# A change to a kernel

A Trainium2 kernel in raw Bass. Each change is traced through the code before it is run; then its result is given, and at the end why.

## The inputs

From the reference program:

~~~python
D_MODEL = 1024
BATCH = 1
SEQ = 2048
DEPTH = 1
CHUNK = 64
Q_BLOCK = 128
D_MIX = D_MODEL
D_ATTN = D_MIX // 2
D_RWKV = D_MIX - D_ATTN
DH_A = 64
DV_A = 2 * DH_A
H_A = D_ATTN // DV_A
ROT_DIM = DH_A // 4
ROPE_THETA = 500000.0
QK_NORM_EPS = 1e-6
SUBLN_EPS = 1e-5
RWKV_HEAD = 64
H_R = D_RWKV // RWKV_HEAD
DECAY_LORA = 64
AAA_LORA = 64
GATE_LORA = 128
LN_X_EPS = 64e-5
RWKV_COLS = 3 * D_RWKV + DECAY_LORA + AAA_LORA + GATE_LORA
D_IN = 3 * D_ATTN + RWKV_COLS
N_GROUPS = 4
EXPERTS_PER_GROUP = 8
N_EXPERTS = N_GROUPS * EXPERTS_PER_GROUP
TOP_K = 2
D_EXPERT = 512
MOE_BLOCK = 128
NORM_EPS = 1e-6
kernel_name = 'hymba_diffattn_rwkv7_hmoe_block'
_drawn_inputs = setup_inputs
def setup_inputs(seed: int = 0) -> dict:
    key = jax.random.key(seed)
    ks = iter(jax.random.split(key, 32))
    f32 = jnp.float32
    L = DEPTH
    nrm = lambda shape, sc: jax.random.normal(next(ks), shape, f32) * sc
    uni = lambda shape, lo, hi: jax.random.uniform(next(ks), shape, f32, lo, hi)
    return {
        'x': nrm((BATCH, SEQ, D_MODEL), 1.0),
        'ln1_g': 1.0 + nrm((L, D_MODEL), 0.02),
        'w_in': nrm((L, D_MODEL, D_IN), D_MODEL ** -0.5),
        'q_norm_g': 1.0 + nrm((L, DH_A), 0.02),
        'k_norm_g': 1.0 + nrm((L, DH_A), 0.02),
        'lambda_q1': nrm((L, DH_A), 0.1),
        'lambda_k1': nrm((L, DH_A), 0.1),
        'lambda_q2': nrm((L, DH_A), 0.1),
        'lambda_k2': nrm((L, DH_A), 0.1),
        'subln_g': 1.0 + nrm((L, DV_A), 0.02),
        'shift_mu': uni((L, RWKV_COLS), 0.0, 1.0),
        'w0': uni((L, D_RWKV), -6.5, -1.5),
        'w_lora_up': nrm((L, DECAY_LORA, D_RWKV), 0.1),
        'a0': nrm((L, D_RWKV), 0.1),
        'a_lora_up': nrm((L, AAA_LORA, D_RWKV), AAA_LORA ** -0.5),
        'g_lora_up': nrm((L, GATE_LORA, D_RWKV), GATE_LORA ** -0.5),
        'k_k': 0.85 + nrm((L, D_RWKV), 0.02),
        'k_a': 1.0 + nrm((L, D_RWKV), 0.02),
        'r_k': nrm((L, D_RWKV), 0.1),
        'ln_x_g': 1.0 + nrm((L, D_RWKV), 0.02),
        'ln_x_b': nrm((L, D_RWKV), 0.02),
        'w_out': nrm((L, D_MIX, D_MODEL), D_MIX ** -0.5),
        'ln2_g': 1.0 + nrm((L, D_MODEL), 0.02),
        'w_router_group': nrm((L, D_MODEL, N_GROUPS), D_MODEL ** -0.5),
        'b_router_group': nrm((L, N_GROUPS), 0.01),
        'w_router_expert': nrm((L, D_MODEL, N_EXPERTS), D_MODEL ** -0.5),
        'b_router_expert': nrm((L, N_EXPERTS), 0.01),
        'w_exp_gate': nrm((L, N_EXPERTS, D_MODEL, D_EXPERT), D_MODEL ** -0.5),
        'w_exp_up': nrm((L, N_EXPERTS, D_MODEL, D_EXPERT), D_MODEL ** -0.5),
        'w_exp_down': nrm((L, N_EXPERTS, D_EXPERT, D_MODEL), D_EXPERT ** -0.5),
    }
def setup_inputs(seed=0):
    import zlib
    import numpy as np
    out = dict(_drawn_inputs(seed))
    spreads = {}
    factors = {'k_norm_g': 8.992,
     'lambda_q1': 64.0,
     'w_lora_up': 2.739,
     'a0': 2.672,
     'k_k': 10.58,
     'k_a': 3.524,
     'ln_x_g': 9.498,
     'ln_x_b': 3.942,
     'b_router_group': 18.569,
     'b_router_expert': 13.527,
     'q_norm_g': 2.687,
     'lambda_k2': 3.045,
     'subln_g': 4.393,
     'ln2_g': 3.472}
    for name, (base, spread) in spreads.items():
        noise = np.random.default_rng([zlib.crc32(name.encode()), seed]).standard_normal(out[name].shape)
        drawn = base * np.exp(spread * noise) if base else spread * noise
        out[name] = __import__('jax').numpy.asarray(drawn.astype(out[name].dtype))
    for name, factor in factors.items():
        out[name] = (out[name] * factor).astype(out[name].dtype)
    return out
~~~

## The kernel

This version passes the check below. Parts that the changes do not touch are left out, as marked.

~~~python
from contextlib import ExitStack
import concourse.bass as bass
from concourse import mybir
import numpy as np
F32 = mybir.dt.float32
I32 = mybir.dt.int32
U32 = mybir.dt.uint32
ACT = mybir.ActivationFunctionType
ALU = mybir.AluOpType
AX = mybir.AxisListType.X
P = 128
D = 1024
S = 2048
KC = D // P
GT = 256
# ... lines 16 to 21 left out
NPAIR = 4
C = 64
# ... lines 24 to 31 left out
NB = 2 * S // BT + 2 * NE
# ... lines 33 to 43 left out
    def sb(self, name, shape, dt=F32):
        return self.ctx.enter_context(self.nc.sbuf_tensor(f"{self.tag}_{name}", shape, dt))
# ... lines 46 to 67 left out
for _p in range(NPAIR):
# ... lines 69 to 75 left out
for _p in range(NPAIR):
# ... lines 77 to 89 left out
def project(nc, io, dr, first_head):
    with ExitStack() as ctx:
# ... lines 92 to 96 left out
        ident = m.sb("ident", [P, P])
# ... lines 98 to 133 left out
        s_first = m.sem("first")
# ... lines 135 to 142 left out
        s_xs = m.sem("xs")
# ... lines 144 to 165 left out
        s_act = m.sem("act")
        s_dve = m.sem("dve")
# ... lines 168 to 183 left out
        def _(sp):
# ... lines 185 to 189 left out
            sp.dma_start(ident[:, :], io["c_ident"]).then_inc(s_first, 16)
# ... lines 191 to 242 left out
        def _(pe):
# ... lines 244 to 246 left out
            def transpose_x(g, t):
                pe.wait_ge(s_xs, XT * g + t + 1)
                pe.wait_ge(s_xnT, XT * g + t + 1)
                for k in range(KC):
                    ins = pe.transpose(tp[:, k, :], xt[:, t, k * P:(k + 1) * P], ident[:, :])
                ins.then_inc(s_tp, 1)
            def group(g, half):
                pe.wait_ge(s_xnT, XT * g + XT + 1)
                na = nd = 0
                for j, (kind, i) in enumerate(MAIN):
# ... lines 257 to 272 left out
                    for what, p in AUX_A[j]:
# ... lines 274 to 279 left out
                        elif what == "a":
                            pe.wait_ge(s_mixed, RT * g + 3)
                            lhs, rhs = loras[64:128, 0, cs], lo[64:128, 0, :]
                        elif what == "g":
                            pe.wait_ge(s_sig, g + 1)
                            lhs, rhs = loras[:, 1, cs], lot[:, 1, :]
                        elif what == "kk":
# ... lines 287 to 304 left out
        def _(act):
# ... lines 306 to 320 left out
            ch = Count(s_act, 0, XT)
# ... lines 322 to 326 left out
            with act.Fori(0, NG) as g:
                ch = Count(s_act, g + 1, XT)
                na = 0
                for j, (kind, i) in enumerate(MAIN):
# ... lines 331 to 334 left out
                    elif kind == "qk":
# ... lines 336 to 360 left out
                    for what, p in AUX_A[j]:
# ... lines 362 to 366 left out
                        elif what == "a":
                            ins = act.activation(za[:, 1, :], src, ACT.Tanh, bias=ncol[:, 4 + p:5 + p], scale=0.5)
                        elif what == "g":
                            act.wait_ge(o_g, 64 * g + 16 * p + 16)
                            ins = act.activation(gout[:, :], src, ACT.Copy)
                        elif what == "kk":
# ... lines 373 to 379 left out
        def _(dve):
# ... lines 381 to 398 left out
            def group(g, half):
                ch = Count(s_dve, g, 2 * RT - 14 + 4 * 7 + 8 * 3)
# ... lines 401 to 403 left out
                for j, (kind, i) in enumerate(MAIN):
# ... lines 405 to 428 left out
                    for what, p in AUX_A[j]:
                        ready = NA * g + ORDER_A.index((what, p)) + 3
                        if what == "kk":
# ... lines 432 to 442 left out
                            for x, left in enumerate((za[:, 1, :], kmod[:, :])):
                                at = 2 + (x if p < NPAIR // 2 else 1 - x)
# ... lines 445 to 508 left out
def attention_steps():
    steps = []
    for k in range(NU + LAG + 3):
# ... lines 512 to 526 left out
        if 0 <= k - LAG - 3 < NU:
            u = k - LAG - 3
            t, s = UNITS[u]
            steps += [("values", u)] + ([("out", t)] if u == last_unit(t) else [])
    return steps
def attend(nc, io, dr, keep):
    with ExitStack() as ctx:
# ... lines 534 to 537 left out
        ident = m.sb("ident", [P, P])
# ... lines 539 to 571 left out
        s_dve = m.sem("dve")
        block = ctx.enter_context(nc.Block())
        STEPS = attention_steps()
        def after(eng, sem, n):
# ... lines 576 to 578 left out
        def _(sp):
            def load(h):
                x = h % 2
                after(sp, s_sc, NU_H * (h - 1))
# ... lines 583 to 585 left out
                after(sp, s_pv, NU_H * (h - 1))
                sp.dma_start(vh[x][:, :, :], dr["v"][:, h * P:(h + 1) * P].rearrange("(t p) n -> p t n", p=P))\
                    .then_inc(s_ldv[x], 16)
            for dst, src in ((lams[:, :, :], io["lams"]), (mask[:, :, :], io["c_mask"]), (ident[:, :], io["c_ident"])):
# ... lines 590 to 594 left out
        def _(pe):
            pe.wait_ge(s_const, 48)
            for kind, u in STEPS:
                if kind == "scores":
# ... lines 599 to 602 left out
                    after(pe, s_exp, u - 1)
                    halves = [slice(64 * c, 64 * c + 64) for c in range(2)]
                    diag = s == i // 4
                    for c, rows in enumerate(halves):
                        ins = pe.matmul(sc[u % 2][:, c, 0:w], qT[h % 2][rows, i * P:(i + 1) * P],
                                        kT[h % 2][rows, s * SEG:s * SEG + w], start=True, stop=not diag)
                    if diag:
                        for c, rows in enumerate(halves):
                            ins = pe.matmul(sc[u % 2][:, c, w - C:w], mask[rows, 0, :], mask[rows, 1, C:],
                                            start=False, stop=True)
                    ins.then_inc(s_sc, 1)
                if kind == "turn":
                    pe.wait_ge(s_pd, u + 1)
                    after(pe, s_pt, u - 1)
                    for b in range(width(u) // P):
                        ins = pe.transpose(ptp[u % 2][:, b * P:(b + 1) * P],
                                           pd[:, u % 4, b * P:(b + 1) * P], ident[:, :])
                    ins.then_inc(s_tr, 1)
                if kind == "values":
# ... lines 622 to 626 left out
                    if s == 0:
                        after(pe, s_o, t - 1)
# ... lines 629 to 631 left out
                                        start=(n == 0), stop=(n == i))
                    ins.then_inc(s_pv, 1)
        @block.scalar
        def _(act):
            act.wait_ge(s_lam, 3)
            act.activation(lam[:, 2:4], lam[:, 0:2], ACT.Exp).then_inc(s_lam, 1)
            for kind, u in STEPS:
                if kind == "soft":
                    (t, s), w = UNITS[u], width(u)
                    act.wait_ge(s_mx, u + 1)
                    after(act, s_pd, u + 1 - RE)
                    for c in range(2):
                        ins = act.activation(e[:, u % RE, c, 0:w], sc[u % 2][:, c, 0:w], ACT.Exp,
                                             bias=nmx[:, t % RE, c, s:s + 1], accum_out=sums[:, t % RE, c, s:s + 1])
                    ins.then_inc(s_exp, 1)
                if kind == "maxima":
                    t = u
                    n = t % NT // 4 + 1
                    act.wait_ge(s_df, t + 1)
                    act.activation(f[:, t % RE, :, 0:n], f[:, t % RE, :, 0:n], ACT.Exp).then_inc(s_f, 1)
                if kind == "turn":
                    w = width(u)
                    act.wait_ge(s_tr, u + 1)
                    after(act, s_pv, u - 1)
                    act.activation(pt[:, u % 2, 0:w], ptp[u % 2][:, 0:w], ACT.Copy).then_inc(s_pt, 1)
        @block.gpsimd
        def _(pool):
            for kind, u in STEPS:
                if kind == "scale":
                    (t, s), w = UNITS[u], width(u)
                    pool.wait_ge(s_cf, t + 1)
                    after(pool, s_pd, u - 1)
                    pool.tensor_scalar(tt[:, u % 2, 0:w], e[:, u % RE, 1, 0:w], cf[:, t % RE, 1, s:s + 1], None,
                                       ALU.mult).then_inc(s_t, 1)
        @block.vector
        def _(dve):
            dve.wait_ge(s_const, 48)
            pairs = lams[:, :, :].rearrange("p (a b) n -> p a b n", b=2)
            dve.tensor_tensor(pairs[:, :, 0, :], pairs[:, :, 0, :], pairs[:, :, 1, :], ALU.mult).then_inc(s_lam, 2)
            dve.wait_ge(s_lam, 2)
            dve.tensor_reduce(lam[:, 0:2], pairs[:, :, 0, :], AX, ALU.add).then_inc(s_lam, 1)
            dve.wait_ge(s_lam, 4)
            dve.tensor_tensor(lam[:, 4:5], lam[:, 3:4], lam[:, 2:3], ALU.subtract).then_inc(s_lam, 1)
            dve.memset(sign[:, 0:1], 1.0)
            dve.wait_ge(s_lam, 5)
            dve.tensor_scalar(sign[:, 1:2], lam[:, 4:5], -LAMBDA_INIT, None, ALU.add).then_inc(s_sign, 1)
            dve.wait_ge(s_sign, 1)
            ch = Count(s_dve, 0, 5 * NT * H_A)
            for kind, u in STEPS:
                if kind == "soft":
                    (t, s), w = UNITS[u], width(u)
                    dve.wait_ge(s_sc, u + 1)
                    dve.tensor_reduce(nmx[:, t % RE, :, s], sc[u % 2][:, :, 0:w], AX, ALU.max, negate=True)\
                        .then_inc(s_mx, 1)
                if kind in ("maxima", "stats"):
                    t = u
                    n, r = t % NT // 4 + 1, t % RE
                    nm, den, rd, rs = (small[:, k, :] for k in range(4))
                if kind == "maxima":
                    dve.wait_ge(s_mx, last_unit(t) + 1)
                    link(dve, ch, dve.tensor_reduce(nm, nmx[:, r, :, 0:n], AX, ALU.min))
                    dve.tensor_tensor(f[:, r, :, 0:n], wide(nm, n), nmx[:, r, :, 0:n], ALU.subtract).then_inc(s_df, 1)
                if kind == "stats":
                    dve.wait_ge(s_f, t + 1)
                    link(dve, ch, dve.tensor_tensor(cf[:, r, :, 0:n], f[:, r, :, 0:n], sums[:, r, :, 0:n], ALU.mult))
                    link(dve, ch, dve.tensor_reduce(den, cf[:, r, :, 0:n], AX, ALU.add))
                    link(dve, ch, dve.reciprocal(rd, den))
                    link(dve, ch, dve.tensor_tensor(rs, rd, sign[:, :], ALU.mult))
                    dve.tensor_tensor(cf[:, r, :, 0:n], f[:, r, :, 0:n], wide(rs, n), ALU.mult).then_inc(s_cf, 1)
                    dve.wait_ge(s_cf, t + 1)
                if kind == "combine":
                    (t, s), w = UNITS[u], width(u)
                    dve.wait_ge(s_t, u + 1)
                    after(dve, s_tr, u - 3)
                    dve.scalar_tensor_tensor(pd[:, u % 4, 0:w], e[:, u % RE, 0, 0:w],
                                             cf[:, t % RE, 0, s:s + 1], tt[:, u % 2, 0:w], ALU.mult, ALU.add)\
                        .then_inc(s_pd, 1)
                if kind == "out":
                    t = u
                    dve.wait_ge(s_pv, last_unit(t) + 1)
# ... lines 712 to 723 stand in the diff
    return {key: n + 1 for n, key in enumerate(order)}
def recur(nc, io, dr, keep, ahead):
    with ExitStack() as ctx:
        m = Pool(nc, ctx, "rw")
        cin = [m.sb(f"cin{n}", [P, NPAIR, ROW]) for n in range(LOADS)]
        eye = m.sb("eye", [P, C])
        mgbk = m.sb("mgbk", [P, 2, 2 * C])
        mgl = m.sb("mgl", [P, 3, C])
        ident = m.sb("ident", [P, P])
# ... lines 733 to 739 stand in the diff
        state = [m.sb(f"state{n}", [P, NPAIR, C]) for n in range(2)]
        w4 = m.sb("w4", [P, NPAIR, 2, C])
        l8 = m.sb("l8", [P, NPAIR, C])
        q0, q1, q2, q3 = (m.sb(f"q{n}", [P, NPAIR, C]) for n in range(4))
        ty = [m.sb(f"ty{n}", [P, NPAIR, 2 * C]) for n in range(2)]
        sa0 = m.sb("sa0", [P, NPAIR, C])
        ds_ = m.sb("ds", [P, NPAIR, C])
        y = keep["y"]
        ps = [m.ps(f"ps{n}", [P, NPAIR, 4 * C]) for n in range(4)]
        s_const = m.sem("const")
        s_ld = [m.sem(f"ld{n}") for n in range(LOADS)]
        s_pe = m.sem("pe")
        s_act = m.sem("act")
        s_dve = m.sem("dve")
        s_init = m.sem("init")
        s_w0 = m.sem("w0_done")
        block = ctx.enter_context(nc.Block())
        on_pe, on_act, on_dve = counts(PE_TURN), counts(ACT_TURN), counts(DVE_TURN)
        HALVES = [slice(0, C), slice(C, P)]
        LO, HI, PAIR = slice(0, C), slice(C, 2 * C), slice(0, 2 * C)
        W0, PAIR2 = slice(2 * C, 3 * C), slice(2 * C, 4 * C)
        def live(c):
            return 0 <= c < NCH
        def first(p):
# ... lines 764 to 775 stand in the diff
            for dst, src in ((eye[:, :], io["c_eye"]), (mgbk[:, :, :], io["c_mgbk"]), (mgl[:, :, :], io["c_mgl"]),
                             (ident[:, :], io["c_ident"])):
                sp.dma_start(dst, src).then_inc(s_const, 16)
            for c in range(LOADS):
                sp.dma_start(cin[c][:, :, :], dr["chunks"][c]).then_inc(s_ld[c], 16)
            ahead(sp)
            for c in range(LOADS, NCH):
                sp.wait_ge(s_pe, on_pe["y1", c - LOADS])
                sp.wait_ge(s_dve, on_dve["st", c - LOADS])
                sp.dma_start(cin[c % LOADS][:, :, :], dr["chunks"][c]).then_inc(s_ld[c % LOADS], 16)
        @block.gpsimd
        def _(pool):
            for c in range(NCH):
                pool.wait_ge(s_dve, on_dve["gbk", c])
                for h in range(2):
                    rows = HALVES[h]
                    ins = pool.tensor_tensor(split(w2[c % 2][rows, :, W0]), g[c % RINGS["g"]][rows, :, 2 * h:2 * h + 2, LO],
                                             eye[rows, :].unsqueeze(1).unsqueeze(1).broadcast_to([C, 2, 2, C]), ALU.add)
                ins.then_inc(s_w0, 1)
        @block.tensor
        def _(pe):
            A, R, V = slice(0, C), slice(C, 2 * C), slice(4 * C, 5 * C)
# ... lines 798 to 808 stand in the diff
                return slice(2 * C, 3 * C) if p < 2 else slice(3 * C, 4 * C)
            def turn(k):
                S_, B_, A_, N_ = k, k + 1, k + 2, k + 3
                ba, bb, bc, bd = banks(k)
                xs, xa, xn = cin[S_ % LOADS], cin[A_ % LOADS], cin[N_ % LOADS]
                ga, gn, gs = (g[c % RINGS["g"]] for c in (A_, N_, S_))
                if live(S_):
# ... lines 816 to 860 stand in the diff
                    pe.wait_ge(s_w0, A_ + 1)
# ... lines 862 to 935 stand in the diff
            pe.wait_ge(s_const, 64)
            pe.wait_ge(s_init, 1)
            for k in range(-AHEAD, NCH):
                turn(k)
        @block.scalar
        def _(act):
            def copy(name, c, *pairs, after=None):
                act.wait_ge(s_pe, on_pe[after or name, c])
                for dst, src in pairs:
                    ins = act.activation(dst, src, ACT.Copy)
                ins.then_inc(s_act, 1)
            def turn(k):
                S_, B_, A_ = k, k + 1, k + 2
                ba, bb, bc, bd = banks(k)
# ... lines 950 to 973 stand in the diff
        def _(dve):
            def add(name, c, new, src, old):
                dve.wait_ge(s_pe, on_pe[name, c])
                dve.tensor_tensor(new[:, :, :], src, old[:, :, :], ALU.add).then_inc(s_dve, 1)
            def turn(k):
                S_, B_, A_, N_ = k, k + 1, k + 2, k + 3
                ba, bb, bc, bd = banks(k)
                if live(N_):
                    dve.wait_ge(s_pe, on_pe["gl", N_])
                    dve.tensor_tensor(gl[N_ % RINGS["gl"]][:, :, :, :], bb[:, :, LO].unsqueeze(2).broadcast_to([P, NPAIR, 3, C]),
                                      mgl[:, :, :].unsqueeze(1).broadcast_to([P, NPAIR, 3, C]), ALU.mult).then_inc(s_dve, 1)
                    dve.wait_ge(s_pe, on_pe["gbk", N_])
                    for r in range(2):
                        ins = dve.tensor_tensor(g[N_ % RINGS["g"]][:, r].rearrange("p (h q) n -> p h q n", h=2),
                                                whole(bd)[:, r].rearrange("p (h q) n -> p h q n", h=2),
                                                mgbk[:, :, :].unsqueeze(2).broadcast_to([P, 2, 2, 2 * C]), ALU.mult)
                    ins.then_inc(s_dve, 1)
                if live(S_):
                    low = HALVES[1]
                    dve.wait_ge(s_pe, on_pe["s2", S_])
                    dve.tensor_copy(sv[S_ % RINGS["sv"]][low, 2:4, :].rearrange("p q (r n) -> p r q n", r=2),
                                    split(ba[low, :, LO])).then_inc(s_dve, 1)
                if live(A_):
                    dve.wait_ge(s_pe, on_pe["r2", A_])
                    dve.tensor_tensor(q0[:, :, :], bd[:, :, HI], w2[A_ % 2][:, :, W0], ALU.add).then_inc(s_dve, 1)
# ... lines 999 to 1005 stand in the diff
                                      cin[S_ % LOADS][:, :, 5 * C:5 * C + 1].broadcast_to([P, NPAIR, C]), ALU.mult)\
                        .then_inc(s_dve, 1)
                if live(A_):
                    dve.wait_ge(s_dve, on_dve["r2", A_])
                    add("r3q", A_, q1, bd[:, :, LO], q0)
                    dve.wait_ge(s_dve, on_dve["r3q", A_])
                    add("r4", A_, q2, bd[:, :, LO], q1)
                if live(B_):
                    dve.wait_ge(s_dve, on_dve["r6", B_])
                    add("r8", B_, q5[B_ % 2], ba[:, :, LO], q3)
            dve.memset(state[0][:, :, :], 0.0).then_inc(s_init, 1)
            dve.wait_ge(s_const, 64)
            for k in range(-AHEAD, NCH):
                turn(k)
NEG = -1e30
class Early:
    def __init__(self, nc, io, dr, keep, ctx):
        m = Pool(nc, ctx, "me")
        self.dr, self.blank = dr, io["c_blank"]
        self.before = m.sb("before", [P, P])
        self.ones = m.sb("ones", [P, P])
        self.caps = m.sb("caps", [P, 2, NE])
        self.bnum = m.sb("bnum", [P, 2])
        self.w_out = keep["w_out"]
        self.w_rt = m.sb("w_rt", [P, KC, 4 + NE])
        self.b_rt = m.sb("b_rt", [P, 4 + NE])
        self.cols = keep["cols"]
        self.subln = m.sb("subln", [P, P])
        self.ident = keep["ident"]
        self.mean2 = m.sb("mean2", [P, P])
        self.giota = m.sb("giota", [P, NE])
        self.eiota = m.sb("eiota", [P, NE])
        self.bg = m.sb("bg", [P, 2, 2, NPAIR, GT])
        self.s_const, self.s_wout, self.s_blank = m.sem("const"), m.sem("wout"), m.sem("blank")
        self.s_bg = [m.sem(f"bg_ld{x}") for x in range(2)]
        self.consts = [(self.w_rt[:, :, :], io["w_rt"]),
                       (self.b_rt[:, :], io["b_rt"]), (self.cols[:, :], io["cols"]), (self.subln[:, :], io["subln"]),
                       (self.ident[:, :], io["c_ident"]), (self.mean2[:, :], io["c_mean2"]),
                       (self.giota[:, :], io["c_giota"]), (self.eiota[:, :], io["c_eiota"]),
                       (self.before[:, :], io["c_before"]), (self.ones[:, :], io["c_ones"]),
                       (self.caps[:, :, :], io["c_caps"]), (self.bnum[:, :], io["c_bnum"])]
        self.n_const = 16 * len(self.consts)
        self.w_v = io["w_out"][0].rearrange("(k p) n -> p k n", p=P)
    def load_bg(self, sp, T):
        for n, src in enumerate((self.dr["bonus"], self.dr["g"])):
            sp.dma_start(self.bg[:, T % 2, n], src[:, :, T * GT:(T + 1) * GT].rearrange("a p n -> p a n"))\
                .then_inc(self.s_bg[T % 2], 16)
    def ahead(self, sp):
        sp.dma_start(self.dr["table"].rearrange("(p n) w -> p (n w)", p=P), self.blank).then_inc(self.s_blank, 16)
        for dst, src in self.consts:
            sp.dma_start(dst, src).then_inc(self.s_const, 16)
        sp.dma_start(self.w_out[:, :, :], self.w_v).then_inc(self.s_wout, 16)
        for T in range(2):
            self.load_bg(sp, T)
class Weights:
    def __init__(self, nc, io, res, ctx):
        m = Pool(nc, ctx, "ew")
        self.io = io
        self.wgu = [res[:, c:c + 2 * KC * DE].rearrange("p (k a n) -> p k a n", k=KC, a=2) for c in (0, 2 * NT * DA)]
        self.wd = [res[:, 2 * KC * DE + x * 4 * D:2 * KC * DE + (x + 1) * 4 * D].rearrange("p (k n) -> p k n", n=D)
                   for x in range(2)]
        self.s_wi = [m.sem(f"wi{x}") for x in range(2)]
        self.s_wo = [m.sem(f"wo{x}") for x in range(2)]
    def gate_up(self, sp, e, x):
        for n, src in enumerate((self.io["w_exp_gate"], self.io["w_exp_up"])):
            sp.dma_start(self.wgu[x][:, :, n, :], src[0, e].rearrange("a (k p) n -> p (a k) n", p=P)).then_inc(self.s_wi[x], 16)
    def down(self, sp, e, x):
        sp.dma_start(self.wd[x], self.io["w_exp_down"][0, e].rearrange("a (k p) n -> p (a k) n", p=P)).then_inc(self.s_wo[x], 16)
def merge(nc, io, dr, keep, early, weights):
    with ExitStack() as ctx:
        m = Pool(nc, ctx, "mg")
        w_out, w_rt, b_rt, cols, subln, ident, mean2, giota, eiota, bg = (
            early.w_out, early.w_rt, early.b_rt, early.cols, early.subln, early.ident, early.mean2, early.giota,
            early.eiota, early.bg)
        s_const, s_wout, s_bg, N_CONST = early.s_const, early.s_wout, early.s_bg, early.n_const
        before, ones, caps, bnum = early.before, early.ones, early.caps, early.bnum
        y, o_all = keep["y"], keep["o"]
        rec, slot = keep["rec"], keep["slot"]
        eps = m.sb("eps", [P, 3])
        xin = m.sb("xin", [P, 2, XT, D])
# ... lines 1086 to 1089 left out
        mix = m.sb("mix", [P, 2, 2 * NPAIR, GT])
# ... lines 1091 to 1164 left out
        def _(sp):
# ... lines 1166 to 1168 left out
            def turn(i, x, prep, mean, main, late):
# ... lines 1170 to 1181 left out
                for t in range(XT):
                    rows = bass.ds(T * GT + t * P, P)
                    sp.wait_ge(s_h, 2 * T + t + 2)
                    sp.dma_start(io["out"][0, rows, :], hb[:, t, :]).then_inc(o_h[t], 16)
# ... lines 1186 to 1188 left out
                    sp.dma_start(dr["hn"][rows, :], hn[:, t, :]).then_inc(o_hn[t], 16)
# ... lines 1190 to 1217 left out
        def _(pe):
            def project_tile(i, x, t, between=None):
                T = 2 * i + x
                tok = slice(t * P, (t + 1) * P)
# ... lines 1222 to 1225 left out
                for n in range(2):
                    for k in range(KC):
# ... lines 1228 to 1231 left out
                        ins = pe.matmul(po[:, n, :], mix[:, x, k, tok], w_out[:, k, 512 * n:512 * n + 512],
                                        start=(k == 0), stop=(k == KC - 1))
                ins.then_inc(s_proj, 1)
            def transpose_h(tile, t):
                pe.wait_ge(s_hn, tile + 1)
                for k in range(KC):
                    ins = pe.transpose(ph[:, k, :], hn[:, t, k * P:(k + 1) * P], ident[:, :])
# ... lines 1239 to 1255 left out
            def transpose_o(i, x, t, first):
# ... lines 1257 to 1259 left out
                if not (first and t == 0):
                    pe.wait_ge(s_oTc, tile)
                for h in range(H_A):
                    ins = pe.transpose(pt[:, h * P:(h + 1) * P], tile_o(n, z, t)[:, h * P:(h + 1) * P], ident[:, :])
# ... lines 1264 to 1268 left out
            def turn(i, x, prep, mean, main, late):
# ... lines 1270 to 1285 left out
                elif late:
# ... lines 1287 to 1357 left out
        def _(dve):
# ... lines 1359 to 1440 left out
            def turn(i, x, prep, mean, main, late):
# ... lines 1442 to 1483 left out
                elif late:
# ... lines 1485 to 1492 left out
                if prep:
                    for p in range(NPAIR):
# ... lines 1495 to 1499 left out
                    dve.tensor_tensor(mix[:, z, NPAIR:, :], yf, bg[:, z, 1], ALU.mult).then_inc(s_mix, 1)
# ... lines 1501 to 1517 left out
def experts(nc, io, dr, keep, weights):
    with ExitStack() as ctx:
        m = Pool(nc, ctx, "ex")
        wgu, wd, s_wi, s_wo = weights.wgu, weights.wd, weights.s_wi, weights.s_wo
        ident, cols = keep["ident"], keep["cols"]
# ... lines 1523 to 1527 left out
        rows = m.sb("rows", [P, 2 * P], U32)
# ... lines 1529 to 1543 left out
        py = m.ps("py", [P, 512])
# ... lines 1545 to 1570 left out
        def blocks_of(eng, v):
            n = eng.value_load(keep["blocks"][0:1, 0, bass.ds(v, 1)], min_val=2, max_val=S // BT + 1)
            first = eng.value_load(keep["blocks"][0:1, 1, bass.ds(v, 1)], min_val=0, max_val=NB - 2)
            return n, first
        def below(b, top):
            return nc.s_assert_within(b, 0, top, skip_runtime_bounds_check_because="the experts' blocks add up to at most NB")
        @block.sync
        def _(sp):
            def refill(i, q):
                n, first = blocks_of(sp, 4 * i + q - 2)
                sp.wait_ge(s_pgu, first + n)
                weights.gate_up(sp, bass.ds(EPG * q + i, 1), q % 2)
                sp.wait_ge(s_py, first + n)
# ... lines 1584 to 1593 left out
        def _(pool):
# ... lines 1595 to 1597 left out
            def next_x(b):
                pool.wait_ge(s_x, 16 * b + 16)
                pool.sem_inc(s_apart, 1)
                pool.tensor_copy(idx[:, :], rows[:, bass.ds(b + 2, 1)]).then_inc(s_idx, 1)
# ... lines 1602 to 1606 left out
            def rows_acc(b, x):
                pool.tensor_copy(ida[:, :], rows[:, bass.ds(b, 1)]).then_inc(s_ida, 1)
# ... lines 1609 to 1612 left out
            def scatter(b, x):
                pool.wait_ge(o_y, 16 * b + 32)
                pool.sem_inc(s_apart, 1)
                pool.tensor_copy(idy[:, :], rows[:, bass.ds(b, 1)]).then_inc(s_idy, 1)
# ... lines 1617 to 1626 left out
            for b, (to, sem) in enumerate(((xf, s_xf), (xb, s_x))):
                pool.indirect_dma_start(to[:, :], None, hn2, bass.IndirectOffsetOnAxis(rows[:, b:b + 1], 0),
# ... lines 1629 to 1650 left out
        def _(pe):
            def transpose_x(x=xb):
                for k in range(4):
                    ins = pe.transpose(px[:, k, :], x[:, k * P:(k + 1) * P], ident[:, :])
# ... lines 1655 to 1662 left out
            def transpose_h(b):
                pe.wait_ge(s_hh, b + 1)
                pe.wait_ge(s_hT, b + 1)
                for part in range(2):
                    ins = pe.transpose(phT[:, part * P:(part + 1) * P], hh[:, part * P:(part + 1) * P], ident[:, :])
# ... lines 1668 to 1686 left out
            def rest(i, x, n, first):
                with pe.Fori(0, n - 1) as j:
                    body(below(first + j + 1, NB - 1), x, below(first + j, NB - 1), i, x)
            def turn(i, x, n, first):
                pe.wait_ge(s_wi[1 - x], 32 * (i + x) + 32)
                pe.sem_inc(s_apart_pe, 1)
                body(below(first + n, NB - 1), 1 - x, below(first + n - 1, NB - 1), i, x)
            for n in range(2):
                pe.wait_ge(s_te, n + 1)
                pe.transpose(ptab[:, n, 0, 0:P], te[:, n].rearrange("p h t -> p (h t)"), ident[:, :]).then_inc(s_pte, 1)
                pe.wait_ge(s_tg, n + 1)
                pe.transpose(ptab[:, n, 1, 0:P], tg[:, n].rearrange("p h t -> p (h t)"), ident[:, :]).then_inc(s_ptg, 1)
# ... lines 1699 to 1705 left out
            with pe.Fori(0, NE // 2 - 1) as i:
                for x in range(2):
                    n, first = blocks_of(pe, 2 * i + x)
                    rest(i, x, n, first)
                    turn(i, x, n, first)
            i = NE // 2 - 1
            n, first = blocks_of(pe, 2 * i)
            rest(i, 0, n, first)
            turn(i, 0, n, first)
            n, first = blocks_of(pe, 2 * i + 1)
            rest(i, 1, n, first)
            last = below(first + n - 1, NB - 1)
# ... lines 1718 to 1745 left out
        def _(dve):
# ... lines 1747 to 1756 left out
            def add(b, x, turn):
                dve.wait_ge(s_py, b + 1)
                dve.wait_ge(s_acc[x], 16 * turn + 16)
                dve.wait_ge(o_y, 16 * b + 16)
                dve.scalar_tensor_tensor(yb[x][:, :], py[:, :], gates[:, bass.ds(b, 1)], acc[x][:, :],
                                         ALU.mult, ALU.add).then_inc(s_yb, 1)
# ... lines 1763 to 1772 left out
            for n in range(2):
                dve.wait_ge(s_pte, n + 1)
                dve.tensor_copy(rows[:, n * P:(n + 1) * P], ptab[:, n, 0, 0:P]).then_inc(s_rows, 1)
# ... lines 1776 to 1787 left out
def build(nc, io, out):
    def scratch(name, shape, dt=F32):
        return nc.dram_tensor(name, shape, dt).ap()
    dr = {
        "qk": scratch("qk_s", [8, P, S]), "v": scratch("v_s", [S, DA]),
        "chunks": scratch("chunks_s", [NCH, P, NPAIR, ROW]),
        "hn": scratch("hn_s", [S, D]), "table": scratch("table_s", [TABLE, 2]), "spare": scratch("spare_s", [2, P, 1]),
        "bonus": scratch("bonus_s", [NPAIR, P, S]), "g": scratch("g_s", [NPAIR, P, S]),
    }
    io["out"] = out
    with ExitStack() as ctx:
# ... lines 1799 to 1808 left out
        keep["ident"], keep["cols"] = m.sb("ident", [P, P]), m.sb("cols", [P, PC_N])
# ... lines 1810 to 1822 left out
def constants():
# ... lines 1824 to 1833 left out
    ones2 = np.kron(np.eye(2), np.ones((64, 64))).astype(np.float32)
# ... lines 1835 to 1847 left out
    return {"c_ident": np.eye(P, dtype=np.float32), "c_ones2": ones2, "c_cosin": cosin,
# ... lines 1849 to 1872 left out
    both = np.concatenate([np.asarray(inputs["w_router_group"])[0], np.asarray(inputs["w_router_expert"])[0]], 1)
    arrays["w_rt"] = np.ascontiguousarray(both.reshape(KC, P, 4 + NE).transpose(1, 0, 2))
    both = np.concatenate([np.asarray(inputs["b_router_group"])[0], np.asarray(inputs["b_router_expert"])[0]])
# ... lines 1876 to 1887 left out
~~~

## The check

Each version is built for the chip and then run in the instruction-level simulator with its race detector on. The run must end, and the outputs must be finite and agree with the reference within bounds. A version can fail by a data race, a semaphore race, a deadlock, NaN or inf, wrong values, a read of memory that it has not written, or a refusal by the build. The simulator fills memory that was never written with NaN and refuses most reads of bytes that still belong to an earlier tile.

## Change 1, to the kernel above

~~~diff
--- before.py
+++ after.py
@@ -712,12 +712,12 @@
                     h, i = t // NT, t % NT
                     dve.tensor_copy(keep["o"][:, i, h * P:(h + 1) * P], op[t % 2][:, 0:P]).then_inc(s_o, 1)
             ch.end("attend, VectorE")
-PE_TURN = (("s1", 0), ("gl", 3), ("r1", 2), ("gbk", 3), ("s2", 0), ("r5", 1), ("r2", 2), ("s3", 0), ("r6", 1), ("tok", 2),
+PE_TURN = (("s1", 0), ("gl", 3), ("r5", 1), ("gbk", 3), ("bk", 2), ("r1", 2), ("s2", 0), ("r2", 2), ("s3", 0), ("v", 2), ("r6", 1),
            ("r3q", 2), ("r3l", 2), ("r7", 1), ("y1", 0), ("r4", 2), ("y2", 0), ("r8", 1), ("s0", 1))
-ACT_TURN = (("s1", 0), ("r1", 2), ("sa", 0), ("r5", 1), ("r2", 2), ("tok", 2), ("r3l", 2), ("r7", 1), ("y", 0))
+ACT_TURN = (("s1", 0), ("r5", 1), ("bk", 2), ("r1", 2), ("sa", 0), ("r2", 2), ("v", 2), ("r3l", 2), ("r7", 1), ("y", 0))
 DVE_TURN = (("gl", 3), ("gbk", 3), ("sa", 0), ("r2", 2), ("s3", 0), ("r6", 1), ("st", 0), ("r3q", 2), ("r4", 2), ("r8", 1))
 AHEAD = 3
-RINGS = {"gl": 3, "g": 4, "tbk": 2, "sv": 3}
+RINGS = {"gl": 3, "g": 4, "tbk": 3, "sv": 3}
 LOADS = 5
 def counts(turn):
     order = [(name, k + ahead) for k in range(-AHEAD, NCH) for name, ahead in turn if 0 <= k + ahead < NCH]
@@ -733,7 +733,7 @@
         gl = [m.sb(f"gl{n}", [P, NPAIR, 3, C]) for n in range(RINGS["gl"])]
         old = keep["first_head"].rearrange("p a s -> p (a s)").rearrange("p (n r q c) -> p n r q c", n=4, r=2, q=NPAIR)
         g = [old[:, n] for n in range(RINGS["g"])]
-        tbk = [m.sb(f"tbk{n}", [P, NPAIR, 2 * C]) for n in range(RINGS["tbk"])]
+        tbk = [m.sb(f"tbk{n}", [P, 2, NPAIR, C]) for n in range(RINGS["tbk"])]
         sv = [m.sb(f"sv{n}", [P, NPAIR, 2 * C]) for n in range(RINGS["sv"])]
         w2 = [m.sb(f"w2{n}", [P, NPAIR, 3 * C]) for n in range(2)]
         q5 = [m.sb(f"q5{n}", [P, NPAIR, C]) for n in range(2)]
@@ -764,12 +764,16 @@
             return p % 2 == 0
         def whole(couple):
             return couple.rearrange("p a n -> p (a n)").rearrange("p (r q n) -> p r q n", r=2, q=NPAIR)
+        def keys(couple):
+            return couple.rearrange("p (r a) n -> p r (a n)", r=2)[:, :, 0:NPAIR * C]
+        def values(couple, rows):
+            return couple[rows, 1::2, 0:2 * C]
         def split(ap):
             return ap.rearrange("p (r q) n -> p r q n", r=2)
         def banks(k):
             a, b, c, d = 0, 1, 2, 3
             for _ in range(k + AHEAD):
-                a, b, c, d = d, a, c, b
+                a, b, c, d = d, a, b, c
             return ps[a], ps[b], ps[c], ps[d]
         @block.sync
         def _(sp):
@@ -798,11 +802,12 @@
             AR, BK = slice(0, 2 * C), slice(2 * C, 4 * C)
             def product(out, lhs, rhs, start=True, stop=True):
                 return pe.matmul(out, lhs, rhs, start=start, stop=stop)
-            def heads():
-                for q in range(2):
-                    for p in (q, q + 2):
-                        for r in range(2):
-                            yield p, r, HALVES[r], HALVES[p // 2], HALVES[1 - p // 2], 2 * r + p % 2
+            def head(p, r):
+                return p, r, HALVES[r], HALVES[p // 2], HALVES[1 - p // 2], 2 * r + p % 2
+            def by_features():
+                return [head(q + 2 * h, r) for q in range(2) for h in range(2) for r in range(2)]
+            def by_tokens():
+                return [head(q + 2 * h, r) for q in range(2) for r in range(2) for h in range(2)]
             def features(r):
                 return slice(r * C, (r + 1) * C)
             def b_of(p):
@@ -816,45 +821,57 @@
                     if S_ > 0:
                         pe.wait_ge(s_dve, on_dve["st", S_ - 1])
                     pe.wait_ge(s_pe, on_pe["s0", S_])
-                    for p, r, f, t, u, j in heads():
+                    for p, r, f, t, u, j in by_features():
                         ins = product(ba[t, j, LO], xs[f, p, A], state[S_ % 2][f, p, :], False, not first(p))
                     ins.then_inc(s_pe, 1)
                 if live(N_):
                     pe.wait_ge(s_ld[N_ % LOADS], 16 * (N_ // LOADS) + 16)
                     if live(k):
                         pe.wait_ge(s_dve, on_dve["r8", k])
-                    for p, r, f, t, u, j in heads():
+                    for p, r, f, t, u, j in by_features():
                         ins = product(bb[t, j, LO], xn[f, p, A], xn[f, p, b_of(p)])
                     ins.then_inc(s_pe, 1)
-                if live(A_):
-                    pe.wait_ge(s_dve, on_dve["gbk", A_])
+                if live(B_):
+                    pe.wait_ge(s_dve, on_dve["r4", B_])
                     if live(k - 1):
                         pe.wait_ge(s_act, on_act["y", k - 1])
                     elif live(k + 1):
-                        pe.wait_ge(s_act, on_act["tok", k + 1])
-                    l = gl[A_ % RINGS["gl"]]
-                    for p, r, f, t, u, j in heads():
-                        product(bc[t, j, HI], l[t, j, 0, :], ga[t, r, p, LO])
-                        ins = product(bc[t, j, LO], ga[t, r, p, LO], l[t, j, 0, :])
+                        pe.wait_ge(s_act, on_act["v", k + 1])
+                    l = gl[B_ % RINGS["gl"]]
+                    for p, r, f, t, u, j in by_features():
+                        product(bc[f, p, LO], q2[t, j, :], eye[t, :])
+                        ins = product(bc[f, p, HI], l[t, j, 1, :], q2[t, j, :])
                     ins.then_inc(s_pe, 1)
                 if live(N_):
-                    for p, r, f, t, u, j in heads():
+                    for p, r, f, t, u, j in by_features():
                         ins = product(whole(bd)[:, r, p, :], xn[f, p, BK], xn[f, p, AR])
+                    ins.then_inc(s_pe, 1)
+                if live(A_):
+                    if live(N_):
+                        pe.wait_ge(s_dve, on_dve["gl", N_])
+                    else:
+                        pe.wait_ge(s_dve, on_dve["r8", S_])
+                    for p, r, f, t, u, j in by_features():
+                        ins = product(keys(bb)[:, r, p * C:(p + 1) * C], xa[f, p, BK], eye[f, :])
+                    ins.then_inc(s_pe, 1)
+                    pe.wait_ge(s_dve, on_dve["gbk", A_])
+                    if live(B_):
+                        pe.wait_ge(s_act, on_act["r5", B_])
+                    l = gl[A_ % RINGS["gl"]]
+                    for q in range(2):
+                        for r in range(2):
+                            for h in range(2):
+                                p, r, f, t, u, j = head(q + 2 * h, r)
+                                product(bc[t, j, HI], l[t, j, 0, :], ga[t, r, p, LO])
+                            for h in range(2):
+                                p, r, f, t, u, j = head(q + 2 * h, r)
+                                ins = product(bc[t, j, LO], ga[t, r, p, LO], l[t, j, 0, :])
                     ins.then_inc(s_pe, 1)
                 if live(S_):
                     pe.wait_ge(s_dve, on_dve["r8", S_])
                     pe.wait_ge(s_act, on_act["s1", S_])
-                    for p, r, f, t, u, j in heads():
+                    for p, r, f, t, u, j in by_tokens():
                         ins = product(ba[t, j, LO], q5[S_ % 2][t, j, :], sa0[t, j, :])
-                    ins.then_inc(s_pe, 1)
-                if live(B_):
-                    pe.wait_ge(s_dve, on_dve["r4", B_])
-                    if live(N_):
-                        pe.wait_ge(s_dve, on_dve["gl", N_])
-                    l = gl[B_ % RINGS["gl"]]
-                    for p, r, f, t, u, j in heads():
-                        product(bb[f, p, LO], q2[t, j, :], eye[t, :])
-                        ins = product(bb[f, p, HI], l[t, j, 1, :], q2[t, j, :])
                     ins.then_inc(s_pe, 1)
                 if live(A_):
                     pe.wait_ge(s_act, on_act["r1", A_])
@@ -862,74 +879,79 @@
                     if live(N_):
                         pe.wait_ge(s_dve, on_dve["gbk", N_])
                     w = w2[A_ % 2]
-                    for p, r, f, t, u, j in heads():
-                        product(bd[t, j, 0:2 * C], w[t, j, 0:C], w[t, j, C:3 * C])
-                        ins = product(bd[t, j, 2 * C:3 * C], w[t, j, C:2 * C], w[t, j, 0:C])
+                    for q in range(2):
+                        for r in range(2):
+                            for h in range(2):
+                                p, r, f, t, u, j = head(q + 2 * h, r)
+                                product(bd[t, j, 0:2 * C], w[t, j, 0:C], w[t, j, C:3 * C])
+                            for h in range(2):
+                                p, r, f, t, u, j = head(q + 2 * h, r)
+                                ins = product(bd[t, j, 2 * C:3 * C], w[t, j, C:2 * C], w[t, j, 0:C])
                     ins.then_inc(s_pe, 1)
                 if live(S_):
                     pe.wait_ge(s_act, on_act["sa", S_])
                     pe.wait_ge(s_dve, on_dve["sa", S_])
-                    for p, r, f, t, u, j in heads():
-                        ins = product(ba[f, p, LO], tbk[S_ % RINGS["tbk"]][:, p, features(r)], sv[S_ % RINGS["sv"]][:, p, features(r)])
+                    for p, r, f, t, u, j in by_features():
+                        ins = product(ba[f, p, LO], tbk[S_ % RINGS["tbk"]][:, r, p, :], sv[S_ % RINGS["sv"]][:, p, features(r)])
+                    ins.then_inc(s_pe, 1)
+                if live(A_):
+                    for p in (0, 2, 1, 3):
+                        u = HALVES[1 - p // 2]
+                        ins = product(values(bb, u)[:, p % 2, :], xa[:, p, V], ident[:, :])
                     ins.then_inc(s_pe, 1)
                 if live(B_):
                     pe.wait_ge(s_act, on_act["r5", B_])
-                    for p, r, f, t, u, j in heads():
-                        ins = product(bb[t, j, LO], ty[0][f, p, LO], ty[0][f, p, HI])
+                    if live(A_):
+                        pe.wait_ge(s_act, on_act["r1", A_])
+                    for p, r, f, t, u, j in by_features():
+                        ins = product(bc[t, j, LO], ty[0][f, p, LO], ty[0][f, p, HI])
                     ins.then_inc(s_pe, 1)
                 if live(A_):
-                    for p in (0, 2, 1, 3):
-                        product(bc[HALVES[1 - p // 2], p, PAIR2], xa[:, p, V], ident[:, :])
-                    for p in range(NPAIR):
-                        ins = product(bc[:, p, PAIR], xa[:, p, BK], ident[:, :])
-                    ins.then_inc(s_pe, 1)
                     pe.wait_ge(s_dve, on_dve["r2", A_])
                     pe.wait_ge(s_act, on_act["r2", A_])
-                    for p, r, f, t, u, j in heads():
+                    for p, r, f, t, u, j in by_tokens():
                         ins = product(bd[t, j, LO], w4[t, j, 1, :], q0[t, j, :])
                     ins.then_inc(s_pe, 1)
                     if live(S_):
                         pe.wait_ge(s_dve, on_dve["s3", S_])
-                    for p, r, f, t, u, j in heads():
+                    for p, r, f, t, u, j in by_tokens():
                         ins = product(ba[t, j, LO], w4[t, j, 0, :], w4[t, j, 1, :])
                     ins.then_inc(s_pe, 1)
                 if live(B_):
                     pe.wait_ge(s_dve, on_dve["r6", B_])
                     l = gl[B_ % RINGS["gl"]]
-                    for p, r, f, t, u, j in heads():
-                        product(bb[f, p, LO], q3[t, j, :], eye[t, :])
-                        ins = product(bb[f, p, HI], l[t, j, 2, :], q3[t, j, :])
+                    for p, r, f, t, u, j in by_features():
+                        product(bc[f, p, LO], q3[t, j, :], eye[t, :])
+                        ins = product(bc[f, p, HI], l[t, j, 2, :], q3[t, j, :])
                     ins.then_inc(s_pe, 1)
                 if live(S_):
                     if live(A_):
-                        pe.wait_ge(s_act, on_act["tok", A_])
-                    elif live(k - 1):
-                        pe.wait_ge(s_act, on_act["y", k - 1])
-                    for p, r, f, t, u, j in heads():
-                        ins = product(bc[f, p, LO], state[S_ % 2][f, p, :], xs[f, p, R], first(p), False)
+                        pe.wait_ge(s_act, on_act["v", A_])
+                    for p, r, f, t, u, j in by_features():
+                        ins = product(bb[f, p, LO], state[S_ % 2][f, p, :], xs[f, p, R], first(p), False)
                     ins.then_inc(s_pe, 1)
                 if live(A_):
                     pe.wait_ge(s_dve, on_dve["r3q", A_])
                     pe.wait_ge(s_act, on_act["r3l", A_])
-                    for p, r, f, t, u, j in heads():
+                    for p, r, f, t, u, j in by_tokens():
                         ins = product(bd[t, j, LO], l8[t, j, :], q1[t, j, :])
                     ins.then_inc(s_pe, 1)
                 if live(S_):
                     pe.wait_ge(s_pe, on_pe["y1", S_])
-                    for p, r, f, t, u, j in heads():
-                        ins = product(bc[f, p, LO], sv[S_ % RINGS["sv"]][:, p, features(r)], gs[:, r, p, HI], False, not first(p))
+                    for p, r, f, t, u, j in by_features():
+                        ins = product(bb[f, p, LO], sv[S_ % RINGS["sv"]][:, p, features(r)], gs[:, r, p, HI], False, not first(p))
                     ins.then_inc(s_pe, 1)
                 if live(B_):
                     pe.wait_ge(s_act, on_act["r7", B_])
                     if not live(A_) and live(S_):
                         pe.wait_ge(s_dve, on_dve["s3", S_])
-                    for p, r, f, t, u, j in heads():
+                    for p, r, f, t, u, j in by_features():
                         ins = product(ba[t, j, LO], ty[1][f, p, LO], ty[1][f, p, HI])
                     ins.then_inc(s_pe, 1)
-                    pe.wait_ge(s_act, on_act["tok", B_])
+                    pe.wait_ge(s_act, on_act["v", B_])
                     if live(A_):
                         pe.wait_ge(s_dve, on_dve["r4", A_])
-                    for p, r, f, t, u, j in heads():
+                    for p, r, f, t, u, j in by_tokens():
                         ins = product(bd[t, j, LO], g[B_ % RINGS["g"]][u, r, p, LO], sv[B_ % RINGS["sv"]][u, p, features(r)],
                                       first(p), False)
                     ins.then_inc(s_pe, 1)
@@ -950,24 +972,24 @@
                 top, low = HALVES
                 if live(S_):
                     copy("s1", S_, (sa0[:, :, :], ba[:, :, LO]))
+                if live(B_):
+                    copy("r5", B_, (ty[0][:, :, :], bc[:, :, PAIR]))
                 if live(A_):
+                    copy("bk", A_, (tbk[A_ % RINGS["tbk"]].rearrange("p r a n -> p r (a n)"), keys(bb)))
                     copy("r1", A_, (w2[A_ % 2][:, :, PAIR], bc[:, :, PAIR]))
                 if live(S_):
                     copy("sa", S_, (sv[S_ % RINGS["sv"]][top, 0:2, :].rearrange("p q (r n) -> p r q n", r=2),
                                     split(ba[top, :, LO])), after="s2")
-                if live(B_):
-                    copy("r5", B_, (ty[0][:, :, :], bb[:, :, PAIR]))
                 if live(A_):
                     act.wait_ge(s_dve, on_dve["r2", A_])
                     copy("r2", A_, (w4[:, :, :, :], bd.rearrange("p a (x y n) -> p a x y n", x=2, y=2)[:, :, :, 0, :]))
                     v = sv[A_ % RINGS["sv"]]
-                    copy("tok", A_, (v[low, 0:2, :], bc[low, 0:2, PAIR2]), (v[top, 2:4, :], bc[top, 2:4, PAIR2]),
-                         (tbk[A_ % RINGS["tbk"]][:, :, :], bc[:, :, PAIR]))
+                    copy("v", A_, (v[low, 0:2, :], values(bb, low)), (v[top, 2:4, :], values(bb, top)))
                     copy("r3l", A_, (l8[:, :, :], ba[:, :, LO]))
                 if live(B_):
-                    copy("r7", B_, (ty[1][:, :, :], bb[:, :, PAIR]))
+                    copy("r7", B_, (ty[1][:, :, :], bc[:, :, PAIR]))
                 if live(S_):
-                    copy("y", S_, (y[:, :, S_ * C:(S_ + 1) * C], bc[:, :, LO]), after="y2")
+                    copy("y", S_, (y[:, :, S_ * C:(S_ + 1) * C], bb[:, :, LO]), after="y2")
             for k in range(-AHEAD, NCH):
                 turn(k)
         @block.vector
@@ -999,7 +1021,7 @@
                 if live(S_):
                     add("s3", S_, ds_, ba[:, :, LO], state[S_ % 2])
                 if live(B_):
-                    add("r6", B_, q3, bb[:, :, LO], q2)
+                    add("r6", B_, q3, bc[:, :, LO], q2)
                 if live(S_):
                     dve.wait_ge(s_dve, on_dve["s3", S_])
                     dve.tensor_tensor(state[1 - S_ % 2][:, :, :], ds_[:, :, :],
~~~

### Trace

1. Hunks in order.
 - Turn tables: PE gets `("r5",1)` before gbk, new `("bk",2)`, and `v` in place of `tok`; ACT likewise. `RINGS["tbk"]` goes 2 to 3.
 - `tbk` shape becomes [P, 2, NPAIR, C].
 - `keys` and `values` views are added, and `banks` rotates `d, a, b, c`.
 - `heads` splits into `by_features` and `by_tokens`.
 - PE: r5, r6, r7 move to `bc`; y moves to `bb`; bk and v go to `bb`; r1 gets a wait on act r5; r2 is regrouped; the `elif` before y1 goes.
 - ACT: r5 earlier, bk new, v without tbk, r7 from `bc`, y from `bb`.
 - DVE: r6 reads `bc`.

2. Tables against code. PE emits s1, gl, r5, gbk, bk, r1, s2, r2, s3, v, r6, r3q, r3l, r7, y1, r4, y2, r8, s0, which equals `PE_TURN`. ACT emits s1, r5, bk, r1, sa, r2, v, r3l, r7, y, which equals `ACT_TURN`. The DVE order is untouched. Each name has one increment per live chunk, so `counts` values match. Every printed `"tok"` lookup is replaced.

3. Rotation. Each `ps` is 4*256*4 = 4096 bytes, two banks, rows 0-1 and rows 2-3. From turn k to k+1: d becomes a, a becomes b, b becomes c, c becomes d. s0 for B is put in `bd`, and s1 for the same chunk adds in the next `ba`: the same tensor. s0 opens with `first(p)` for p = 0 and 2, and `by_tokens` also issues q = 0 first, so p = 1 and 3 find cleared bits. No PE write to that tensor lies between s0 and s1. The sum holds.

4. `bb` at turn k was `ba` at k-1. Does gl overwrite an unread r8 or r3l result? `pe.wait_ge(s_dve, on_dve["r8", k])` covers r8; s3 and r3l readers were waited on before r8. At k = -1 that wait is absent, yet turn -2 wrote r3l of chunk 0 there. The r4 of turn -2 already had `pe.wait_ge(s_act, on_act["r3l", A_])`, so the tensor is free.

5. `keys(bb)` is [P, 2, 512] cut to 256: row 0 columns 0-255 for r = 0, row 2 for r = 1. It overlaps gl's LO columns. The wait `on_dve["gl", N_]` precedes it; for the last turns the wait is r8 of S, the last reader of the old `ba`. Operands: lhsT `xa[f, p, BK]` is 64 by 128, rhs `eye[f, :]` is 64 by 64, output 128 by 64. `eye[t, :]` already serves as the identity on both halves. Row tile r writes bank r, so two row tiles never meet in one bank here.

6. v writes rows 1 and 3, columns 0-127, the same banks ACT reads for bk. Is there a wait on act bk before v? None directly, but r2 precedes v with `pe.wait_ge(s_act, on_act["r1", A_])`, and ACT does bk before r1. The Trainium skill's PSUM page calls the ScalarE queue strict FIFO, and the count of r1 exceeds that of bk. No bank conflict. The slots: p = 0, 1 go to low rows 1, 3; p = 2, 3 to top; ACT copies `values(bb, low)` [64, 2, 128] into `v[low, 0:2, :]`, in agreement.

7. y1 writes `bb` LO over keys and values. `on_act["v", A_]` covers both. With A not live, k = NCH-2 and NCH-1, the removed `elif` guarded y of k-1, which now lies in `bc`. `bb` is then the old `ba`, whose r8 was waited for at s2 by `on_dve["r8", S_]`. Nothing is lost with that wait. Between y1 and y2 only r4 is issued, to `bd`, so no start disturbs the open sum.

8. `bc` at k was `bb` at k-1. r5 waits for act y of k-1, or v of k+1 (k = 0: v of 1; k = -1: v of 0). At k = -2 there is no r5, and r1 waits for dve gbk of 0, after gl of 0 on VectorE. Then r1 waits act r5, r6 waits act r5 and act r1, r7 waits dve r6. Each reuse has its reader ahead of it.

9. `bd` at k was `bc` at k-1, last read by act r7 of chunk k. gbk issues after gl's wait on dve r8 of k; that r8 needed pe r8, which waited act r7. At k = -1 the old content is r1 of 0; r5 now stands before gbk and waits dve r4 of 0, which chains through pe r2 to act r1. In the last three turns r2 and s0 come after a wait on dve r8 of S. Covered at both ends.

10. Rings. `tbk` slot (k+2)%3 was last read by s3 of chunk k-1, before pe bk of this turn. With two slots bk, now earlier than s3, would hit chunk k's slot; three removes that. s2's stationary `tbk[...][:, r, p, :]` is 128 by 64, the same data as before. The S-chunk copy was two turns ago, and act sa of S has a higher count. `sv`, `gl` and `g` keep safe distances: gl slot k%3 was last used by r7 of the previous turn.

11. New issue orders. `by_tokens` puts h = 0 and h = 1 next to each other in one bank r. Do different row tiles collide? The outputs are on `t` halves, disjoint quadrants. The skill's PSUM page measures TensorE row-tile collisions in one bank × quadrant. The old `heads` y1 already placed r = 0 and r = 1 back to back in one bank on disjoint halves. The new r1 and r2 loops cover all eight heads and increment on the last matmul.

12. Deadlock walk: PE r5 needs only previous-turn events; ACT r5 needs pe r5; PE bk needs dve gl; PE r1 needs act r5 and dve gbk; ACT bk and r1 follow; PE s2, then act sa and dve sa, then s3; v waits for nothing new; r6 needs act events already reached. Acyclic, including k = -3 and NCH-1.

13. Operands: ACT bk copies [P, 2, 256] to [P, 2, 256] fp32. The `.rearrange` on a bare `tbk` handle resembles `bd.rearrange`; the step `1::2` is an ordinary slice. `tbk` grows by 2 KiB per partition; the total cannot be formed from the printed lines.

14. Forecast: no fault found. The riskiest new access is v's write into the banks ACT reads for bk, closed by the act r1 wait at r2. Residual risk is in SBUF room and view handling.

Verdict before the run: it passes the check (chance of passing: 84 in 100).

### Result

The version passed the check. It also gave the right result on a Trainium2 chip.

## Why change 1 passed

A near version failed with a data race:

~~~text
PsumBankConflict: PSUM bank conflict (core 0): PE WRITE(rw_ps1) and the earlier DVE READ(rw_ps1) both use PSUM bank 2, partitions 0-31, and nothing orders them: the earlier instruction is DVE instruction #2568 and engine PE is only synchronized with DVE instructions through #2567.
Prior Instruction I-16995 : DVE TensorTensor wait:S[rw_pe]>=575 out=[dt.float32@rw_q51_set:[[256, 128], [1, 256]]] in=[dt.float32@rw_ps1_set:[[1024, 128], [256, 4], [1, 64]], dt.float32@rw_q3_set:[[256, 128], [1, 256]]] op=AluOpType.add  update:S[rw_dve]++1
[cut]
~~~

From that version to this one:

~~~diff
--- before.py
+++ after.py
@@ -850,4 +850,6 @@
                     if live(N_):
                         pe.wait_ge(s_dve, on_dve["gl", N_])
+                    else:
+                        pe.wait_ge(s_dve, on_dve["r8", S_])
                     for p, r, f, t, u, j in by_features():
                         ins = product(keys(bb)[:, r, p * C:(p + 1) * C], xa[f, p, BK], eye[f, :])
~~~

The weakest place is the new bk product into `bb`. The rotation makes `bb` of turn k the `ba` of turn k-1, whose last reader is VectorE's r8 add for chunk k. While `live(N_)` holds, gl has waited for that r8 and bk waits for gl. gl is gone but bk still runs in just one turn, k = NCH-3 = 29. There the latest VectorE wait before bk is r5's `on_dve["r4", B_]`, and VectorE issues r4 immediately before r8. So `else: pe.wait_ge(s_dve, on_dve["r8", S_])` is the only line ordering bk after the read.

The near version lacks that branch, and its message fits exactly. The unordered read writes `rw_q51` from `rw_q3`, so it is r8 of an odd chunk. Its `S[rw_pe]>=575` is r8 of chunk 29: 19*32 = 608 increments, less 33 afterwards. `rw_ps1` is `ba` at 28 and `bb` at 29. TensorE is synchronized through #2567, likely r4; r8 is #2568.

The deciding rule is in the message, and the Trainium skill's PSUM page agrees: a TensorE write and a VectorE read in one bank and quadrant must be ordered. In the kernel before, `bb` was first written in that turn after s2's own r8 wait. The near version on a chip: not run.

The trace in hindsight. The forecast was right. Step 5 decided it: it named r8 of S as the wait that replaces gl's, though step 14 called v's write the riskiest access.

Step 5 is false in "for the last turns": A live with N not live occurs only at k = 29. Step 9 is false in "In the last three turns r2 and s0 come after a wait": r2 runs only at 29 of those, s0 at 29 and 30, neither at 31. Step 10 is false in "s2's stationary": the `tbk` product is s3, while s2 uses `q5` and `sa0`.

The pass settles step 13's doubts on space, which rested on unprinted lines, and on `.rearrange` of a `tbk` handle.

To carry over. When a PSUM product is moved ahead of others in a software-pipelined loop, list for each drain turn which waits vanish with the dead stages, and check that the last reader of the rotated bank is still waited for.
